# A change to a kernel

A Trainium2 kernel in raw Bass. Each change is traced through the code before it is run; then its result is given, and at the end why.

## The inputs

From the reference program:

~~~python
D_MODEL = 2048
BATCH = 1
SEQ = 256
DEPTH = 2
N_META = 16
GRID_W = 64
EPS = 1e-6
NA_HEADS = 8
NA_DIM = 128
NA_WIDTH = NA_HEADS * NA_DIM
WIN_H = 8
WIN_W = 16
NA_QB = 16
NA_KSPAN = NA_QB + WIN_W
ML_HEADS = 4
ML_QK = 128
ML_V = 256
ML_QK_WIDTH = ML_HEADS * ML_QK
ML_WIDTH = ML_HEADS * ML_V
ML_CHUNK = 64
MIX_WIDTH = NA_WIDTH + ML_WIDTH
EVEN_SIZES = (NA_WIDTH, NA_WIDTH, NA_WIDTH, ML_QK_WIDTH, ML_QK_WIDTH, ML_WIDTH, ML_WIDTH, 4 * ML_HEADS)
EVEN_IN = 3 * NA_WIDTH + 2 * ML_QK_WIDTH + 2 * ML_WIDTH + 4 * ML_HEADS
GLA_HEADS = 4
GLA_DK = 256
GLA_DV = 512
GLA_KW = GLA_HEADS * GLA_DK
GLA_VW = GLA_HEADS * GLA_DV
GLA_RANK = 16
GLA_TAU = 16.0
GLA_CHUNK = 64
ODD_SIZES = (GLA_KW, GLA_KW, GLA_VW, GLA_VW, GLA_RANK, GLA_RANK)
ODD_IN = 2 * GLA_KW + 2 * GLA_VW + 2 * GLA_RANK
D_FF = 5632
CONV_W = 3
N_EVEN = (DEPTH + 1) // 2
N_ODD = DEPTH // 2
kernel_name = 'hybrid_natten_mlstm_gla_encoder'
_drawn_inputs = setup_inputs
def setup_inputs(seed: int = 0) -> dict:
    key = jax.random.key(seed)
    ks = jax.random.split(key, 24)
    nrm = lambda kk, shape, scale: jax.random.normal(kk, shape, jnp.float32) * scale
    gain = lambda kk, shape: 1.0 + nrm(kk, shape, 0.02)
    f_bias = jnp.linspace(3.0, 6.0, ML_HEADS, dtype=jnp.float32)
    zeros_h = jnp.zeros((ML_HEADS,), jnp.float32)
    gate_offset = jnp.concatenate([zeros_h, f_bias, zeros_h, f_bias])
    return {
        'x': nrm(ks[0], (BATCH, SEQ, D_MODEL), 1.0),
        'meta_tokens': nrm(ks[1], (N_META, D_MODEL), 1.0),
        'norm_mix': gain(ks[2], (DEPTH, D_MODEL)),
        'norm_ffn': gain(ks[3], (DEPTH, D_MODEL)),
        'ab_w_in': nrm(ks[4], (N_EVEN, D_MODEL, EVEN_IN), D_MODEL ** -0.5),
        'ab_gate_bias': nrm(ks[5], (N_EVEN, 4 * ML_HEADS), 0.01) + gate_offset,
        'ab_q_gain': gain(ks[6], (N_EVEN, NA_DIM)),
        'ab_k_gain': gain(ks[7], (N_EVEN, NA_DIM)),
        'ab_rel_bias': nrm(ks[8], (N_EVEN, NA_HEADS, 2 * WIN_H - 1, 2 * WIN_W - 1), 0.02),
        'ab_ml_gain': gain(ks[9], (N_EVEN, ML_WIDTH)),
        'ab_w_out': nrm(ks[10], (N_EVEN, MIX_WIDTH, D_MODEL), MIX_WIDTH ** -0.5),
        'c_w_in': nrm(ks[11], (N_ODD, D_MODEL, ODD_IN), D_MODEL ** -0.5),
        'c_gate_up': nrm(ks[12], (N_ODD, 2, GLA_RANK, GLA_KW), GLA_RANK ** -0.5),
        'c_gate_bias': nrm(ks[13], (N_ODD, 2, GLA_KW), 0.1),
        'c_head_gain': gain(ks[14], (N_ODD, GLA_VW)),
        'c_w_out': nrm(ks[15], (N_ODD, GLA_VW, D_MODEL), GLA_VW ** -0.5),
        'ffn_w_up': nrm(ks[16], (DEPTH, D_MODEL, 2 * D_FF), D_MODEL ** -0.5),
        'ffn_conv_w': nrm(ks[17], (DEPTH, CONV_W, 2 * D_FF), CONV_W ** -0.5),
        'ffn_conv_b': nrm(ks[18], (DEPTH, 2 * D_FF), 0.01),
        'ffn_w_down': nrm(ks[19], (DEPTH, D_FF, D_MODEL), D_FF ** -0.5),
    }
def setup_inputs(seed=0):
    import zlib
    import numpy as np
    out = dict(_drawn_inputs(seed))
    spreads = {}
    factors = {'ab_q_gain': 8.0,
     'ab_k_gain': 8.0,
     'ab_rel_bias': 49.058,
     'ab_ml_gain': 5.2,
     'c_gate_bias': 2.868,
     'c_head_gain': 19.691,
     'ffn_conv_b': 5.145,
     'norm_ffn': 4.345}
    for name, (base, spread) in spreads.items():
        noise = np.random.default_rng([zlib.crc32(name.encode()), seed]).standard_normal(out[name].shape)
        drawn = base * np.exp(spread * noise) if base else spread * noise
        out[name] = __import__('jax').numpy.asarray(drawn.astype(out[name].dtype))
    for name, factor in factors.items():
        out[name] = (out[name] * factor).astype(out[name].dtype)
    return out
~~~

## The kernel

This version passes the check below. Parts that the changes do not touch are left out, as marked.

~~~python
import numpy as np
import concourse.bass as bass
from concourse import mybir
from contextlib import ExitStack
F32 = mybir.dt.float32
F32R = mybir.dt.float32r
BF16 = mybir.dt.bfloat16
U16 = mybir.dt.uint16
ALU = mybir.AluOpType
ACT = mybir.ActivationFunctionType
AX = mybir.AxisListType
P = 128
D = 2048
KT = D // P
SEQ, META = 256, 16
T = SEQ + META
Q0 = META - 2
TILES = [(0, META), (META, P), (META + P, P)]
EPS = 1e-6
GRID_W, WIN_W, WIN_H, ROWS = 64, 16, 8, SEQ // 64
NA_HEADS, ML_HEADS, GLA_HEADS = 8, 4, 4
# ... lines 22 to 29 left out
RANK = 16
NEG = -1.0e30
AB_COLS, C_COLS = 48 * P, 48 * P
GATES, LRS = 16, 2 * RANK
V_MIX, V_FFN, V_ML, V_GLA, V_QG, V_KG, V_GB = 0, 32, 64, 72, 88, 89, 90
V_N = 106
LEVELS = [("in", H) for H in (1, 2, 4, 8, 16, 32, 64)] + [("edge", META), ("edge", META + P)]
NL = len(LEVELS)
# ... lines 38 to 40 left out
    def link(self, ins):
        ins.then_inc(self.sem, 1)
        self.n += 1
        self.eng.wait_ge(self.sem, self.off + self.n)
# ... lines 45 to 55 left out
def build(nc, x, meta_tokens, norm_mix, norm_ffn, ab_w_in, ab_gate_bias, ab_q_gain, ab_k_gain,
# ... lines 57 to 93 left out
    for g, before in zip(gemms[1:], gemms):
# ... lines 95 to 99 left out
    with ctx:
        place = {"at": 16512}
        def sb(name, shape, dt=F32, at=None):
            size = int(np.prod(shape[1:])) * (2 if dt in (BF16, U16) else 4)
            if at is None:
                at = place["at"]
                place["at"] = (at + size + 31) // 32 * 32
            assert at + size <= 229344, (name, at, size)
            return nc.alloc_sbuf_tensor_at(name, shape, dt, offset=at)
# ... lines 109 to 114 left out
        ident = sb("ident", [P, P])
        ones = sb("ones", [P, P])
# ... lines 117 to 123 stand in the diff
        ntmp = sb("ntmp", [P, 4, T])
        rstd = sb("rstd", [P, T])
        zone = place["at"]
        TB = T * 4
# ... lines 128 to 130 left out
        v_tok = sb("v_tok", [P, 3, D], at=zone + 48 * TB)
        M = zone + 48 * TB + 3 * D * 4
        row_c = sb("row_c", [P, 2, T], at=M)
# ... lines 134 to 140 left out
        ml_ptm = sb("ml_ptm", [P, T], at=M + 8 * TB)
        ml_sum = sb("ml_sum", [P, T], at=M + 9 * TB)
        tail_hi = sb("tail_hi", [P, KT, LRS], F32R, at=M + 5 * TB)
        tail_lo = sb("tail_lo", [P, KT, LRS], F32R, at=M + 5 * TB + KT * LRS * 4)
# ... lines 145 to 150 stand in the diff
        den = sb("den", [P, 8], at=M + 10 * TB + 2 * SW * 4 + 2048 + 192)
        y_ml = sb("y_ml", [P, 8, T], at=zone + 32 * TB)
        q_rev = sb("q_rev", [P, NA_HEADS, 2 * P], at=zone + 24 * TB)
        sq2 = sb("sq2", [P, 2, 2, T], at=M + 2 * TB)
# ... lines 155 to 159 left out
        pt_m = sb("pt_m", [P, 2, T], at=M + 14 * TB)
        na_m = sb("na_m", [META, NA_HEADS, META], at=M + 16 * TB)
        na_mt = sb("na_mt", [META, NA_HEADS, META], at=M + 16 * TB + NA_HEADS * META * 4)
        col = sb("col", [P, 64], at=M)
# ... lines 164 to 173 stand in the diff
        g_hi, g_lo = g_both[:, :, 0, :, :], g_both[:, :, 1, :, :]
        acc = sb("acc", [P, 2, 2, T], at=zone + 2 * MT * TB)
        sg = sb("sg", [P, 2, T], at=zone + (2 * MT + 4) * TB)
        gp = sb("gp", [P, 2, T], at=zone + (2 * MT + 6) * TB)
# ... lines 178 to 183 left out
        pm = [ps[:, 4 + b, :] for b in range(4)]
        names = {}
        def S(name):
            if name not in names:
                names[name] = ctx.enter_context(nc.semaphore(name))
            return names[name]
        landed = [S(f"weights_landed{j}") for j in range(4)]
        all_sems = """const_done gain_in param_in conv_in tail_in c_tail_in meta_in gup_in hi_done split_done used bank_free u_ready conv_mid gates_done
            silu_done mid_done mid_split act_chain dve_chain pool_chain xT_done h_dve h_act par_done par_evac
# ... lines 193 to 198 stand in the diff
            gu_mm gu_x gu_ln gu_min b_done gl_kc gl_km gl_up gl_g gl_cp gl_pv gl_stored
            lmask_done out_done out_evac out_sent sel_done""".split()
        for n in all_sems:
            S(n)
        def bcast(ap, n, at=1):
# ... lines 204 to 212 left out
        HEAD_AT = [0, 11, 24, 35]
        order = sorted((HEAD_AT[hd] + 2 * i, hd, i) for hd in range(GLA_HEADS) for i in range(1 + NL))
        units = [(hd, i) for _, hd, i in order]
# ... lines 216 to 223 left out
        def half_of(ap, l, right):
            H = LEVELS[l][1]
# ... lines 226 to 228 left out
        def total_of(ap, l, right):
            H = LEVELS[l][1]
# ... lines 231 to 250 left out
            hd, e = n // 4, n % 4
            return proj[:, (2 * hd + e) if e < 2 else (8 + 2 * hd + e - 2), :]
# ... lines 253 to 260 stand in the diff
        MAKE = {t0 + k: n0 + k for t0, n0 in ((44, 0), (50, 4), (57, 8), (65, 12)) for k in range(4)}
        HIGH = {61: range(0, 4), 62: range(4, 8), 66: (8, 9), 67: (10, 11), 69: (12, 13), 70: (14, 15)}
        def before(t, table):
            return sum((len(v) if isinstance(v, tuple) else 1) for q, v in table.items() if q < t)
        NORM_V = [V_MIX, V_FFN, V_MIX + KT, V_FFN + KT]
        NORM_READY = [0, 32, 48, 80]
        NORM_EARLY = [0, 8, 12, 8]
        SOON = (0, 1, 3)
        LATE, SOON_LATE = {6: 0, 7: 1}, {5: 0, 7: 1}
        PAIR_BANK = [4 if p % 3 == 0 else 6 if p % 3 == 1 else 2 for p in range(KT // 2)]
        FETCH_AFTER = {0: 0, 2: 1, 4: 2, 6: 3}
# ... lines 272 to 277 stand in the diff
        MIX0, UNIT, PER_HEAD = 15, 3, 9
        WEIGH0 = MIX0 + 10
# ... lines 280 to 302 left out
        def _(sp):
# ... lines 304 to 318 left out
            for p in range(KT // 2):
                c0, n = 2 * p * P, 2 * P
                sp.dma_start(tok[:, 1:3, c0:c0 + n],
                             bass.AP(x.tensor, x.offset + c0, [[D, P], [P * D, 2], [1, n]])).then_inc(S(f"tok_in{p}"), 16)
# ... lines 323 to 337 left out
        def _(pool):
            chain = Chain(pool, S("pool_chain"))
            g_ = nc.gpsimd
            chain.link(g_.memset(ident[:, :], 0.0))
            g_.affine_select(out=ident[:, :], in_=ident[:, :], compare_op=ALU.not_equal, fill=1.0, base=0,
                             pattern=[[-1, P]], channel_multiplier=1).then_inc(S("const_done"), 1)
            pool.wait_ge(S("act_ready"), KT)
            pool.wait_ge(S("ss_ready"), 1)
            g_.memset(v_tok[:, 0, 1024:2048], 0.0).then_inc(S("pads"), 1)
            chain.link(g_.memset(strip[:, :, :], 0.0))
            for d in range(2):
                sgn = 1 - 2 * d
                g_.affine_select(out=strip[:, d, :], in_=strip[:, d, :], compare_op=ALU.is_ge, fill=NEG,
                                 base=sgn * (META + P), pattern=[[-sgn, SW]],
                                 channel_multiplier=sgn).then_inc(S("mask_done"), 1)
# ... lines 353 to 359 stand in the diff
            for hd in range(ML_HEADS):
                pool.wait_ge(S("po_sq"), hd + 1)
                g_.tensor_tensor(e_sq[:, 0, :], e_sq[:, 0, :], e_sq[:, 1, :], ALU.add).then_inc(S("po_sum"), 1)
            pool.wait_ge(S("ml_made"), 8)
            g_.memset(v_tok[:, 0, 0:1024], 0.0)
            g_.memset(pt_m[:, :, :], 0.0).then_inc(S("pads"), 1)
            chain.link(g_.memset(winmask[:, :], 0.0))
            for half_ in range(2):
                w = winmask[64 * half_:64 * half_ + 64, 0:GRID_W - WIN_W]
                chain.link(g_.affine_select(out=w, in_=w, compare_op=ALU.is_ge, fill=NEG,
                                            base=WIN_W // 2 - (GRID_W - 1), pattern=[[1, GRID_W - WIN_W]],
                                            channel_multiplier=1))
                w = winmask[64 * half_:64 * half_ + 64, WIN_W:GRID_W]
                chain.link(g_.affine_select(out=w, in_=w, compare_op=ALU.is_gt, fill=NEG,
                                            base=(GRID_W - 1) + WIN_W // 2 - WIN_W, pattern=[[-1, GRID_W - WIN_W]],
                                            channel_multiplier=-1))
            for b in range(4):
                chain.link(g_.memset(bias[:, b, 0:META], 0.0))
            for n in range(2 * NA_HEADS):
                pool.wait_ge(S(f"bias_in{n % 4}"), 32 * (n // 4 + 1))
                b = bias[:, n % 4, META:T].rearrange("p (r c) -> p r c", r=ROWS)
# ... lines 381 to 387 stand in the diff
                m = lmask[:, l, :]
                for d in range(2):
                    hf = m.rearrange("p (g b) -> p g b", b=2 * H)[:, :, (0 if d else H):(H if d else 2 * H)]
                    lo = H if d else 0
                    chain.link(g_.memset(hf, 1.0))
                    chain.link(g_.affine_select(out=hf, in_=hf, compare_op=ALU.is_ge, fill=0.0, base=-lo,
                                                pattern=[[-2 * H, P // (2 * H)], [0, H]], channel_multiplier=1))
# ... lines 395 to 401 stand in the diff
                g_.tensor_tensor(a[:, 0, :], a[:, 0, :], a[:, 1, :], ALU.add).then_inc(S("po_sum"), 1)
        @block.scalar
        def _(act):
            chain = Chain(act, S("act_chain"))
# ... lines 406 to 415 left out
            def load_tail(w, c0, n, o, arrived):
                act.dma_start(tail_w[:, :, o:o + n], bass.AP(w.tensor, w.offset + c0,
                              [[w.shape[1], P], [w.shape[1] * P, KT], [1, n]])).then_inc(S(arrived), 16)
# ... lines 419 to 431 left out
            def hi(g, it, s):
# ... lines 433 to 436 left out
                A(w_hi[:, s % 4, 0:kc * 256], raw[:, s % 4, 0:kc * 256], ACT.Copy).then_inc(S("hi_done"), 1)
# ... lines 438 to 480 left out
            def norm_high(n, k):
                v0 = NORM_V[n]
                if n:
                    act.wait_ge(S("bank_free"), 2 + G[NORM_BEFORE[n]]["gr0"] + k // 2 + 1)
                A(act_hi[:, k, :, :], parted(h[:, k, :]), ACT.Copy, scale=vec[:, v0 + k:v0 + k + 1]).then_inc(S("x_hi"), 1)
            def square(q):
                A(sq[:, 4 * q:4 * q + 4, :], h[:, 4 * q:4 * q + 4, :], ACT.Square).then_inc(S("sq_ready"), 1)
            def norm_early(n):
# ... lines 489 to 492 left out
                if n in SOON[1:]:
                    for q in range(2):
                        square(q)
                        yield
            def norm(n):
                g = G[NORM_BEFORE[n]]
                act.wait_ge(S("used"), 8 * (g["it0"] + g["iters"]))
# ... lines 500 to 505 stand in the diff
                    if n or q == 0:
                        square(q if n else 3)
                    yield
# ... lines 509 to 512 left out
                if n in (0, 2):
# ... lines 514 to 516 left out
                    else:
                        act.wait_ge(S("c_tail_in"), 16)
                    A(tail_hi[:, :, 0:w], tail_w[:, :, o:o + w], ACT.Copy).then_inc(S("tail_high"), 1)
# ... lines 520 to 532 stand in the diff
                    flat = conv[:, :, :, :].rearrange("p a b c -> p (a b c)")
                    A(flat[:, 0:440], pm[2][:, 0:440], ACT.Copy)
                    A(flat[:, 440:704], pm[3][:, 0:264], ACT.Copy)
                    A(vec[:, V_FFN:V_N], pm[3][:, 264 + V_FFN:264 + V_N], ACT.Copy).then_inc(S("par_evac"), 1)
                    yield
            def vt_copy(n, b):
                act.wait_ge(S("vt_done"), n + 1)
# ... lines 540 to 546 stand in the diff
                if n >= 4:
                    act.wait_ge(S("na_biased"), n - 3)
# ... lines 549 to 553 left out
            def even():
                M_ = ML_HEADS
                for t in range(EVEN_TICKS):
                    for n, b in EVEN_VT.get(t - 1, ()):
                        vt_copy(n, b)
                    if t == 1:
                        act.wait_ge(S("ml_sel"), 1)
                        act.wait_ge(S("pads"), 2)
                        for j in range(4):
                            dst = row_f[:, j // 2, :] if j % 2 else row_c[0:M_, j // 2, :]
                            ins = A(dst, pm[j][0:M_, 0:T], ACT.Copy)
                        chain.link(ins)
                    if t == 2:
                        chain.link(A(row_l[:, :, :], row_f[:, :, :], ACT.Abs))
# ... lines 568 to 573 stand in the diff
                    if t == 9:
                        act.wait_ge(S("ml_cols"), 1)
                        A(cols[:, 1:3, :, :, :].rearrange("p a b c d -> p (a b c d)"), pm[0][:, 16:48], ACT.Copy)
                        A(cols[0:META, 0, :, :, :].rearrange("p b c d -> p (b c d)"), pm[0][0:META, 0:16],
                          ACT.Copy).then_inc(S("ml_colc"), 1)
# ... lines 579 to 585 left out
                    if u is not None:
# ... lines 587 to 590 left out
                        if u == 0:
                            act.wait_ge(S("pads"), 3)
                        A(ml_ptm[0:META, t0:t0 + tn], pm[3][0:META, 2 * P:2 * P + tn], ACT.Copy)
                        A(ml_ptt[:, :, t0:t0 + tn], strided(pm[3], [[P, 2], [1, tn]]), ACT.Copy).then_inc(S("ml_ptcopied"), 1)
                    hd = at_tick(t, WEIGH0 + 1, PER_HEAD, M_)
                    if hd is not None:
                        act.wait_ge(S("ml_pv"), hd + 1)
                        A(y_ml[:, 2 * hd:2 * hd + 2, :], ps[:, 4:6, 0:T], ACT.Copy).then_inc(S("ml_stored"), 1)
# ... lines 599 to 650 left out
                    if t == META0 + 2:
                        act.wait_ge(S("nm_ptdone"), 1)
                        A(na_mt[:, :, :], pm[3][0:META, P:2 * P], ACT.Copy).then_inc(S("nm_ptcopied"), 1)
                        act.wait_ge(S("nm_ptcopied"), 1)
                    if t - 3 in NA_AT:
# ... lines 656 to 664 left out
                        A(pt[:, hd % 2, :, t0:t0 + P], strided(pm[2][:, P - 1:P], [[P, 2], [-1, P]]),
                          ACT.Copy).then_inc(S("na_ptcopied"), 1)
                    if t - 1 in WEIGH_AT:
# ... lines 668 to 671 left out
                        A(ntmp[:, hd % 4, :], pm[3][:, 0:T], ACT.Copy).then_inc(S("na_stored"), 1)
                    if t in NA_HIGH:
# ... lines 674 to 677 left out
                        A(act_hi[:, 8 + hd, :, :], parted(ntmp[:, hd % 4, :]), ACT.Copy).then_inc(S("x_hi"), 1)
# ... lines 679 to 687 left out
                    for k in Y_SPLIT.get(t, ()):
                        act.wait_ge(S("used"), 8 * (G["ml_out"]["it0"] - 1) + 5 + k // 4)
                        act.wait_ge(S("ml_made"), k + 1)
                        A(act_hi[:, k, :, :], parted(y_ml[:, k, :]), ACT.Copy).then_inc(S("x_hi"), 1)
# ... lines 692 to 695 left out
            A(vec[:, 0:V_FFN], ps[:, 2, 0:V_FFN], ACT.Copy).then_inc(S("par_evac"), 1)
# ... lines 697 to 702 left out
            def first_weights(q):
                act.wait_ge(landed[q], 16)
                A(w_hi[:, q, :], raw[:, q, :], ACT.Copy).then_inc(S("hi_done"), 1)
            def fill_odd(p):
                act.wait_ge(S("act_ready"), 2 * p + 2)
                b = PAIR_BANK[p]
                A(h[:, 2 * p:2 * p + 2, :], ps[:, b:b + 2, 0:T], ACT.Copy).then_inc(S("h_act"), 1)
# ... lines 710 to 764 left out
            def gla():
                act.wait_ge(S("bank_free"), 2 + G["v_in"]["gr0"])
                for t in range(GL_TICKS):
                    for n in GL_VT.get(t - 1, ()):
                        vt_copy(16 + n, 2 + n % 2)
                    if t - 1 in WEIGH:
# ... lines 771 to 776 stand in the diff
                        g4 = proj[:, 32 + 4 * hd:36 + 4 * hd, Q0:T]
                        A(g4, g4, ACT.Silu).then_inc(S("po_gate"), 1)
                    if t in SQUARE:
                        hd = SQUARE[t]
# ... lines 781 to 790 left out
                    if t in HEAD_AT:
                        hd = HEAD_AT.index(t)
                        if hd >= 2:
                            act.wait_ge(S("gl_g"), units.index((hd - 2, NL)) + 1)
                        A(right_of(hd, "k"), left_of(hd, "k"), ACT.Copy).then_inc(S("gl_kc"), 1)
                    if t in UNIT_AT and units[UNIT_AT[t]] in merges:
                        hd, i = units[UNIT_AT[t]]
                        m = merges.index((hd, i))
                        act.wait_ge(S("gl_up"), steps.index((hd, i - 1)) + 1)
                        if m >= 2:
                            act.wait_ge(S("gl_g"), units.index(merges[m - 2]) + 1)
# ... lines 802 to 807 left out
            def high(k):
                act.wait_ge(S("n_ready"), k + 1)
                act.wait_ge(S("used"), 8 * (G["gl_out0"]["it0"] - 1) + 5 + k // 4)
                A(act_hi[:, k, :, Q0 // 2:], parted(o_tile(k)[:, Q0:T]), ACT.Copy).then_inc(S("x_hi"), 1)
# ... lines 812 to 822 left out
            def ending():
                for t in range(8 * 4 + 6):
                    for b in range(2):
                        q = at_tick(t, 8 + 2 + 2 * b, 8, 4)
                        if q is not None:
                            n = 2 * q + b
                            act.wait_ge(S("out_done"), n + 1)
                            A(ostage[:, b, 512 * q:512 * (q + 1)], pm[n % 4][:, :], ACT.Copy).then_inc(S("out_evac"), 1)
# ... lines 831 to 835 left out
        def _(dve):
            chain = Chain(dve, S("dve_chain"))
# ... lines 838 to 845 left out
            def lo(g, it, s):
                kc = g["ks"][s % g["gs"]]
                dve.wait_ge(S("hi_done"), (it + g["it0"]) * 8 + (s + 1))
                V.tensor_tensor(w_lo[:, s % 4, 0:kc * 256], raw[:, s % 4, 0:kc * 256],
                                w_hi[:, s % 4, 0:kc * 256].bitcast(F32), ALU.subtract).then_inc(S("split_done"), 1)
            def evac(g, i, grp):
# ... lines 852 to 888 left out
                for m in range(2):
                    chain.wait(before[m])
# ... lines 891 to 904 left out
                for m in range(2):
                    k = bass.ds(i * 2 + m, 1)
                    chain.wait(high[m])
# ... lines 908 to 943 left out
            def norm_low(n, k):
                v0, base = NORM_V[n], NORM_READY[n]
                dve.wait_ge(S("x_hi"), base + k + 1)
                V.scalar_tensor_tensor(act_lo[:, k, :, :], parted(h[:, k, :]), vec[:, v0 + k:v0 + k + 1], act_hi[:, k, :, :].bitcast(F32),
                                       ALU.mult, ALU.subtract).then_inc(S("act_ready"), 1)
# ... lines 949 to 970 left out
            def norm_side(n):
                soon = n in SOON
# ... lines 973 to 979 stand in the diff
                        o, w = (0, GATES) if n == 0 else (GATES, LRS)
                        dve.wait_ge(S("tail_high"), n // 2 + 1)
# ... lines 982 to 987 stand in the diff
                yield
                if n in (0, 2):
                    w = GATES if n == 0 else LRS
                    dve.wait_ge(S("tail_done"), n // 2 + 1)
                    ins = V.tensor_tensor(tail[0:w, :], pm[1][0:w, 0:T], rstd[0:w, :], ALU.mult)
                    if n == 0:
# ... lines 994 to 999 stand in the diff
            def mix_x(u):
                hd, tt = u // 3, u % 3
# ... lines 1002 to 1035 left out
            def meta_queries():
# ... lines 1037 to 1041 left out
                V.tensor_tensor(na_m[:, :, :], na_m[:, :, :], bcast(mx, META, 2), ALU.subtract).then_inc(S("nm_max"), 1)
# ... lines 1043 to 1061 left out
            def low(hd):
                dve.wait_ge(S("x_hi"), 24 + hd + 1)
                V.tensor_tensor(act_lo[:, 8 + hd, :, :], parted(ntmp[:, hd % 4, :]), act_hi[:, 8 + hd, :, :].bitcast(F32),
                                ALU.subtract).then_inc(S("act_ready"), 1)
            def even():
                one = bass.AP(ones, 0, [[P, ML_HEADS], [0, T]])
                for t in range(EVEN_TICKS):
                    if t == 4:
# ... lines 1070 to 1073 left out
                        V.tensor_tensor(row_c[0:ML_HEADS, :, :], row_c[0:ML_HEADS, :, :], row_b[:, :, :], ALU.subtract).then_inc(S("ml_c"), 1)
                        dve.wait_ge(S("ml_c"), 1)
                    if t == 5:
                        V.tensor_tensor_scan(turn(row_m, 0), one, turn(row_c[0:ML_HEADS, :, :], 0), 0.0, ALU.mult, ALU.max)
# ... lines 1078 to 1083 stand in the diff
                    u = at_tick(t, MIX0 + 1, UNIT, 3 * ML_HEADS)
                    if u is not None:
                        mix_p(u)
                    u = at_tick(t, MIX0, UNIT, 3 * ML_HEADS)
# ... lines 1088 to 1116 left out
                    for k in Y_SPLIT.get(t, ()):
                        dve.wait_ge(S("x_hi"), KT + k + 1)
                        V.tensor_tensor(act_lo[:, k, :, :], parted(y_ml[:, k, :]), act_hi[:, k, :, :].bitcast(F32),
                                        ALU.subtract).then_inc(S("act_ready"), 1)
# ... lines 1121 to 1123 left out
            def decays():
                for q in range(8):
# ... lines 1126 to 1130 left out
                    V.scalar_tensor_tensor(b2, b2, 0.0, ge[:, :, :], ALU.min, ALU.subtract).then_inc(S("gu_min"), 1)
                    yield
            def gates_side():
                dve.wait_ge(S("act_ready"), NORM_READY[2] + KT)
                V.memset(proj[:, 0:8, 0:Q0], 0.0)
                V.memset(gup[:, :, :], 0.0).then_inc(S("gup_in"), 1)
                yield from norm_side(2)
            def gla():
                dve.wait_ge(S("lmask_done"), 14)
                dve.wait_ge(S("pads"), 5)
                def step(n):
                    hd, i = steps[n]
                    dve.wait_ge(S("gl_g"), units.index((hd, i)) + 1)
                    if i:
                        dve.wait_ge(S("gl_up"), steps.index((hd, i - 1)) + 1)
                    a = [bc[:, d, 2 * hd:2 * hd + 2, :] for d in range(2)]
                    lq, lk, rq, rk = left_of(hd, "q"), left_of(hd, "k"), right_of(hd, "q"), right_of(hd, "k")
                    if i == 0:
                        dve.wait_ge(S("b_done"), 2 * hd + 2)
                        if hd >= 2:
                            dve.wait_ge(S("gl_g"), units.index((hd - 2, NL)) + 1)
# ... lines 1152 to 1173 left out
                def take(u):
# ... lines 1175 to 1178 left out
                    if u >= 1:
                        dve.wait_ge(S("gl_cp"), u)
                    diag = strided(at_t[:, s, 0, META:META + P], [[T + P, 2], [1, P]])
                    if l is None:
                        if hd >= 2:
                            dve.wait_ge(S("gl_pv"), 4 * (hd - 1))
# ... lines 1185 to 1273 left out
        def _(pe):
            mm = nc.tensor.matmul
# ... lines 1276 to 1345 left out
            def norm_side(n):
# ... lines 1347 to 1352 left out
                mm(pm[0][:, 0:T], ones[:, :], sq[:, 0, :], start=True, stop=True).then_inc(S("ss_ready"), 1)
# ... lines 1354 to 1377 left out
            def weigh(o, v0, ptt, ptm):
                mm(o, v_tok[:, 0, v0:v0 + P], ptm, start=True, stop=False)
                mm(o, v_tok[:, 1, v0:v0 + P], ptt[:, 0, :], start=False, stop=False)
                return mm(o, v_tok[:, 2, v0:v0 + P], ptt[:, 1, :], start=False, stop=True)
            def even():
                gr = G["na_in"]["gr0"]
                for t in range(EVEN_TICKS):
                    if t == 0:
                        pe.wait_ge(S("tail_evac"), 1)
# ... lines 1387 to 1390 left out
                    if t == 8:
                        pe.wait_ge(S("ml_nm"), 1)
                        pe.wait_ge(S("ml_en"), 1)
                        for tt, (t0, tn) in enumerate(TILES):
                            for d in range(2):
                                for q, row in enumerate((row_m, row_f)):
                                    o = ((tt * 2 + d) * 2 + q) * 4
                                    ins = mm(pm[0][0:tn, o:o + 4], row[:, d, t0:t0 + tn], ident[0:4, 0:4], start=True, stop=True)
                        ins.then_inc(S("ml_cols"), 1)
# ... lines 1400 to 1412 stand in the diff
                        hd, (t0, tn) = u // 3, TILES[u % 3]
                        if u == 0:
# ... lines 1415 to 1418 left out
                        mm(pm[2][0:tn, 0:T], proj[:, 24 + hd, t0:t0 + tn], proj[:, 28 + hd, :], start=True, stop=True).then_inc(S("ml_scores"), 1)
                    hd = at_tick(t, WEIGH0, PER_HEAD, ML_HEADS)
                    if hd is not None:
                        pe.wait_ge(S("vt_copied"), 8 if hd else 4)
                        pe.wait_ge(S("ml_ptcopied"), 3 * hd + 3)
                        if hd == 0:
                            pe.wait_ge(S("ml_cbk"), ML_HEADS)
# ... lines 1426 to 1441 left out
                    if hd is not None:
                        pe.wait_ge(S("po_sum"), hd + 1)
                        mm(pm[0][:, 0:T], ones[:, :], e_sq[:, 0, :], start=True, stop=True).then_inc(S("po_ss"), 1)
                    if t - 1 in QK_AT:
# ... lines 1446 to 1449 left out
                        else:
                            pe.wait_ge(S("ml_ptcopied"), 3 * ML_HEADS)
# ... lines 1452 to 1457 left out
                    for n, b in EVEN_VT.get(t, ()):
# ... lines 1459 to 1462 left out
                        if n < 2:
                            pe.wait_ge(S("ml_cbk"), ML_HEADS)
                        elif n < 4:
                            pe.wait_ge(S("vt_copied"), n - 1)
                        elif n < 8:
                            pe.wait_ge(S("ml_stored"), 1)
                            pe.wait_ge(S("vt_copied"), n)
                        elif n < 10:
                            pe.wait_ge(S("po_rt"), ML_HEADS)
                        else:
                            pe.wait_ge(S("na_stored"), sum(1 for q in WEIGH_AT if q < t))
                            pe.wait_ge(S("vt_copied"), n)
# ... lines 1475 to 1486 left out
                    if t in NA_AT:
# ... lines 1488 to 1490 left out
                        if n < 2:
                            pe.wait_ge(S("vt_copied"), 10)
                        else:
                            pe.wait_ge(S("na_biased"), n - 1)
                        mm(pm[n % 2][:, 0:T], q_rev[:, hd, t0 - META:t0 - META + P], proj[:, 8 + hd, :], start=True, stop=True).then_inc(S("na_scores"), 1)
# ... lines 1496 to 1504 left out
                    if t in WEIGH_AT:
# ... lines 1506 to 1510 left out
                            pe.wait_ge(S("na_stored"), hd)
                        pe.wait_ge(S("vt_copied"), sum(len(v) for q, v in EVEN_VT.items() if q < t))
# ... lines 1513 to 1526 stand in the diff
                    yield
            def gram(o, l0, ln, r0, rn, L, R):
                for j in range(2):
                    ins = mm(o, L[:, j, l0:l0 + ln], R[:, j, r0:r0 + rn], start=(j == 0), stop=(j == 1))
# ... lines 1531 to 1536 left out
            def gla():
                pe.wait_ge(S("bank_free"), 2 + G["v_in"]["gr0"])
                pe.wait_ge(S("gu_x"), 8)
                for t in range(GL_TICKS):
                    if t in UNIT_AT:
                        unit(UNIT_AT[t])
                    if t in GL_VT or t in WEIGH or t in SUMMED:
                        pe.wait_ge(S("vt_copied"), 16 + before(t, GL_VT))
                        pe.wait_ge(S("gl_stored"), before(t, WEIGH))
                        pe.wait_ge(S("po_rt"), ML_HEADS + before(t, SUMMED))
                    for n in GL_VT.get(t, ()):
                        pe.wait_ge(S("bank_free"), 2 + G["v_in"]["gr0"] + n // 2 + 1)
                        vt(16 + n, ntmp[:, n % 4, :], 2 + n % 2)
                    if t in WEIGH:
# ... lines 1551 to 1557 stand in the diff
            def squares(hd):
                pe.wait_ge(S("po_sum"), 4 + hd + 1)
                mm(pm[2 + hd % 2][:, Q0:T], ones[:, :], bc[:, 0, 2 * hd, Q0:T], start=True, stop=True).then_inc(S("po_ss"), 1)
            def unit(u):
                hd, i = units[u]
                b = pm[u % 2]
                if u >= 2:
                    pe.wait_ge(S("gl_cp"), u - 1)
# ... lines 1566 to 1571 left out
                pe.wait_ge(S("gl_up"), steps.index((hd, i - 1)) + 1)
                if (hd, i) in merges:
                    pe.wait_ge(S("gl_km"), merges.index((hd, i)) + 1)
# ... lines 1575 to 1653 left out
~~~

## The check

Each version is built for the chip and then run in the instruction-level simulator with its race detector on. The run must end, and the outputs must be finite and agree with the reference within bounds. A version can fail by a data race, a semaphore race, a deadlock, NaN or inf, wrong values, a read of memory that it has not written, or a refusal by the build. The simulator fills memory that was never written with NaN and refuses most reads of bytes that still belong to an earlier tile. The race detector takes semaphore waits and drains, with what follows from them, as order. Queue order serves between TensorE's matmuls and transposes, except in the row-tile case below; on another engine it does not order a compute instruction's write after an earlier compute instruction's read, whatever the distance. It also counts as data races, when nothing orders them, two engines on one PSUM bank and 32-partition quadrant, reads included; two matmuls from different row tiles of one tiling mode into one bank and quadrant; and two Pool instructions in which different Q7 cores both read or both write the same 16 partitions, the cores being counted from each operand's start partition. A wait on an engine's compute instruction covers its earlier compute instructions. Most reads of SBUF or PSUM bytes last written under another tensor's name are refused, padding included.

## Change 1, to the kernel above

~~~diff
--- before.py
+++ after.py
@@ -117,7 +117,8 @@
         vec = sb("vec", [P, V_N])
         conv = sb("conv", [P, 2, 4, 2 * FT])
         tail_w = sb("tail_w", [P, KT, GATES + LRS])
-        lmask = sb("lmask", [P, 7, P], BF16, at=place["at"] - KT * (GATES + LRS) * 4)
+        lmask_at = place["at"] - KT * (GATES + LRS) * 4
+        lmask = sb("lmask", [P, 7, P], BF16, at=lmask_at)
         tail = sb("tail", [P, T])
         gate_b = sb("gate_b", [GATES, 1])
         eps = sb("eps", [P, 3])
@@ -145,6 +146,8 @@
         e_sq = sb("e_sq", [P, 2, T], at=M)
         e_rr = sb("e_rr", [P, T], at=M + 16 * TB)
         SW = META + 2 * P + P + META
+        sel_r = sb("sel_r", [P, ML_HEADS, P], F32R, at=zone)
+        row_r = sb("row_r", [P, 2, T], F32R, at=zone + 2 * TB)
         strip = sb("strip", [P, 2, SW], at=M + 10 * TB)
         selrow = sb("selrow", [P, ML_HEADS, P], at=M + 10 * TB + 2 * SW * 4)
         cols = sb("cols", [P, 3, 2, 2, ML_HEADS], at=M + 10 * TB + 2 * SW * 4 + 2048)
@@ -164,10 +167,15 @@
         winmask = sb("winmask", [P, GRID_W], at=M + 256)
         bc = sb("bc", [P, 2, 8, T], at=zone + 16 * TB)
         gup = sb("gup", [P, 2, 8 * P], at=zone + 32 * TB)
+        gup_r = sb("gup_r", [P, 2, 8 * P], F32R, at=zone + 64 * TB)
+        tail_r = sb("tail_r", [P, T], F32R, at=M + 3 * TB)
         ge = sb("ge", [P, 2, T], at=zone + 40 * TB)
         gl_e = proj_all[:, GE:GE + 8 * T].rearrange("p (s k j t) -> p s k j t", s=2, k=2, j=2)
         at_t = sb("at_t", [P, 2, 2, T], at=M + 8 * TB)
         at_m = sb("at_m", [P, 2, T], at=M + 12 * TB)
+        at_r = sb("at_r", [P, T], F32R, at=M + 18 * TB)
+        v_r = sb("v_r", [P, D], F32R, at=zone + 48 * TB)
+        vm = sb("vm", [META, 2, P], at=lmask_at + 7 * P * 2)
         kc = sb("kc", [P, 2, 2, T], at=M + 14 * TB)
         MT = max(PARTS)
         g_both = sb("g_both", [P, MT, 2, 2, T // 2], F32R, at=zone)
@@ -193,6 +201,7 @@
             sq_ready sq_added ss_ready rt_ready rs_ready x_hi act_ready n_ready tail_high tail_split tail_done tail_evac
             vt_done vt_copied qk_sq qk_ss qk_rt qk_ready rq_rt bias_ready
             na_scores na_biased na_max na_exp na_norm na_ptdone na_ptcopied na_pv na_stored mask_done
+            sel_copied row_high row_split gup_high gup_split tail_rhigh tail_rsplit v_low gl_ah gl_al
             nm_scores nm_max nm_exp nm_norm nm_ptdone nm_ptcopied
             pads ml_sel ml_c ml_cbk ml_ln ml_nm ml_en ml_cols ml_colc ml_cb ml_scores ml_x_done ml_w_done ml_pn ml_used
             ml_ptdone ml_ptcopied ml_pv ml_stored ml_normed ml_made po_sq po_sum po_ss po_rt po_gate
@@ -253,8 +262,9 @@
         E_ML, E_NA = list(range(32, 40)), list(range(16, 24))
         GL_TICKS = 80
         GL_VT = {4 * (k + 1): (2 * k, 2 * k + 1) for k in range(8)}
-        WEIGH = {21: 0, 22: 1, 23: 2, 25: 3, 31: 4, 33: 5, 34: 6, 35: 7, 44: 8, 45: 9, 46: 10, 47: 11,
-                 55: 12, 56: 13, 57: 14, 58: 15}
+        WEIGH = {21: 0, 22: 1, 23: 2, 25: 3, 33: 4, 34: 5, 35: 6, 36: 7, 45: 8, 46: 9, 47: 10, 48: 11,
+                 56: 12, 57: 13, 58: 14, 59: 15}
+        AT_SPLIT = {a + 2 * NL + 2: hd for hd, a in enumerate(HEAD_AT)}
         SQUARE = {26: 0, 37: 1, 49: 2, 60: 3}
         SUMMED = {t + 1: hd for t, hd in SQUARE.items()}
         SILU = {42: 0, 48: 1, 56: 2, 64: 3}
@@ -272,6 +282,7 @@
         NORM_BEFORE = [None, "na_out", "down02", "gl_out1"]
         VT_COL = [1024 + P * n for n in range(8)] + [P * n for n in range(8)] + [P * n for n in range(16)]
         EVEN_TICKS = 104
+        ROW_LO = 32
         EVEN_VT = {17: ((0, 0), (1, 1)), 18: ((2, 0), (3, 1)), 27: ((4, 1),), 28: ((5, 1),), 29: ((6, 1),), 30: ((7, 1),),
                    78: ((8, 0), (9, 1)), 87: ((10, 3),), 88: ((11, 3),), 89: ((12, 3),), 94: ((13, 3),), 98: ((14, 3),), 99: ((15, 3),)}
         CB0 = 10
@@ -353,7 +364,9 @@
             pool.wait_ge(S("par_evac"), 2)
             g_.memset(row_c[:, :, :], 0.0).then_inc(S("pads"), 1)
             chain.link(g_.memset(selrow[:, :, :], 0.0))
-            g_.affine_select(out=selrow[:, :, :], in_=selrow[:, :, :], compare_op=ALU.not_equal, fill=1.0, base=0,
+            chain.link(g_.affine_select(out=selrow[:, :, :], in_=selrow[:, :, :], compare_op=ALU.not_equal, fill=1.0, base=0,
+                                        pattern=[[-1, ML_HEADS], [0, P]], channel_multiplier=1))
+            g_.affine_select(out=selrow[:, :, :], in_=selrow[:, :, :], compare_op=ALU.not_equal, fill=1.0, base=-ROW_LO,
                              pattern=[[-1, ML_HEADS], [0, P]], channel_multiplier=1).then_inc(S("sel_done"), 1)
             pool.wait_ge(S("ml_cols"), 1)
             g_.memset(ml_ptm[:, :], 0.0).then_inc(S("pads"), 1)
@@ -381,7 +394,8 @@
                 g_.tensor_tensor(b, b, bcast(winmask[:, :], ROWS), ALU.add).then_inc(S("bias_ready"), 1)
             pool.wait_ge(S("ss_ready"), 3)
             g_.memset(at_m[:, :, :], 0.0)
-            g_.memset(v_tok[:, 0, :], 0.0).then_inc(S("pads"), 1)
+            g_.memset(at_r[:, :].bitcast(F32), 0.0)
+            g_.memset(v_r[:, :].bitcast(F32), 0.0).then_inc(S("pads"), 1)
             pool.wait_ge(S("tail_done"), 2)
             for l in range(7):
                 H = LEVELS[l][1]
@@ -395,7 +409,20 @@
                     g_.affine_select(out=hf, in_=hf, compare_op=ALU.is_ge, fill=0.0, base=lo + H - 1,
                                      pattern=[[2 * H, P // (2 * H)], [0, H]],
                                      channel_multiplier=-1).then_inc(S("lmask_done"), 1)
-            for hd in range(GLA_HEADS):
+            for t in range(GL_TICKS):
+                for n in GL_VT.get(t - 1, ()):
+                    pool.wait_ge(S("vt_copied"), 16 + n + 1)
+                    c = VT_COL[16 + n]
+                    g_.tensor_tensor(v_r[32:32 + META, c:c + P], vm[:, n % 2, :], v_r[0:META, c:c + P].bitcast(F32),
+                                     ALU.subtract).then_inc(S("v_low"), 1)
+                if t in AT_SPLIT:
+                    hd = AT_SPLIT[t]
+                    pool.wait_ge(S("gl_ah"), hd + 1)
+                    g_.tensor_tensor(at_r[64:64 + META, Q0:T], at_m[0:META, hd % 2, Q0:T], at_r[0:META, Q0:T].bitcast(F32),
+                                     ALU.subtract).then_inc(S("gl_al"), 1)
+                if t not in SQUARE:
+                    continue
+                hd = SQUARE[t]
                 pool.wait_ge(S("po_sq"), 4 + hd + 1)
                 a, b = bc[:, 0, 2 * hd:2 * hd + 2, Q0:T], bc[:, 1, 2 * hd:2 * hd + 2, Q0:T]
                 chain.link(g_.tensor_tensor(a, a, b, ALU.add))
@@ -500,6 +527,10 @@
                 for k in range(NORM_EARLY[n], KT):
                     norm_high(n, k)
             def norm_side(n):
+                if n == 2:
+                    act.wait_ge(S("gup_in"), 1)
+                    for j in range(2):
+                        act.dma_start(gup[RANK * j:RANK * (j + 1), j, :], c_gate_up[0, j]).then_inc(S("gup_in"), 16)
                 for q in range(2 if n in SOON[1:] else 0, 4):
                     if n == 0:
                         load_more(q)
@@ -520,13 +551,20 @@
                 if n in SOON[1:]:
                     yield
                 if n == 2:
-                    act.wait_ge(S("gup_in"), 1)
-                    for j in range(2):
-                        act.dma_start(gup[RANK * j:RANK * (j + 1), j, :], c_gate_up[0, j]).then_inc(S("gup_in"), 16)
+                    act.wait_ge(S("gup_in"), 33)
+                    A(gup_r[:, :, :], gup[:, :, :], ACT.Copy).then_inc(S("gup_high"), 1)
                 yield
+                if n == 2:
+                    A(gup_r[2 * LRS:3 * LRS, :, :], gup[0:LRS, :, :], ACT.Copy)
                 act.wait_ge(S("ss_ready"), n + 1)
                 A(rstd[:, :], pm[0][:, 0:T], ACT.Sqrt, bias=eps[:, 0:1], scale=1.0 / D).then_inc(S("rt_ready"), 1)
                 yield
+                if n == 2:
+                    act.wait_ge(S("tail_evac"), 2)
+                    A(tail_r[:, :], tail[:, :], ACT.Copy).then_inc(S("tail_rhigh"), 1)
+                    act.wait_ge(S("tail_rhigh"), 1)
+                    A(tail_r[LRS:2 * LRS, :], tail[0:LRS, :], ACT.Copy).then_inc(S("tail_rhigh"), 1)
+                    yield
                 if n == 0:
                     yield
                     act.wait_ge(S("par_done"), 2)
@@ -540,7 +578,14 @@
                 if n in (0, 8, 16):
                     act.wait_ge(S("pads"), {0: 1, 8: 4, 16: 5}[n])
                 c = VT_COL[n]
-                A(v_tok[0:META, 0, c:c + P], pm[b][0:META, 2 * P:3 * P], ACT.Copy)
+                if n < 16:
+                    A(v_tok[0:META, 0, c:c + P], pm[b][0:META, 2 * P:3 * P], ACT.Copy)
+                else:
+                    if n >= 18:
+                        act.wait_ge(S("v_low"), n - 17)
+                    A(v_r[0:META, c:c + P], pm[b][0:META, 2 * P:3 * P], ACT.Copy)
+                    A(v_r[64:64 + META, c:c + P], pm[b][0:META, 2 * P:3 * P], ACT.Copy)
+                    A(vm[:, n % 2, :], pm[b][0:META, 2 * P:3 * P], ACT.Copy)
                 A(v_tok[:, 1:3, c:c + P], strided(pm[b], [[P, 2], [1, P]]), ACT.Copy).then_inc(S("vt_copied"), 1)
             def load_bias(n):
                 hd, qt = n // 2, n % 2
@@ -568,6 +613,12 @@
                         chain.link(A(row_l[:, :, :], row_l[:, :, :], ACT.Exp, scale=-1.0))
                     if t == 3:
                         A(row_l[:, :, :], row_l[:, :, :], ACT.Ln, bias=1.0).then_inc(S("ml_ln"), 1)
+                    if t == 4:
+                        act.wait_ge(S("sel_done"), 1)
+                        A(sel_r[:, :, :], selrow[:, :, :], ACT.Copy).then_inc(S("sel_copied"), 1)
+                    if t == 6:
+                        act.wait_ge(S("ml_c"), 1)
+                        A(row_r[:, :, :], row_c[:, :, :], ACT.Copy).then_inc(S("row_high"), 1)
                     if t == 7:
                         act.wait_ge(S("ml_nm"), 1)
                         A(row_f[:, :, :], row_l[:, :, :], ACT.Exp).then_inc(S("ml_en"), 1)
@@ -771,6 +822,15 @@
                         n = WEIGH[t - 1]
                         act.wait_ge(S("gl_pv"), n + 1)
                         A(o_tile(n)[:, Q0:T], pm[2 + n % 2][:, Q0:T], ACT.Copy).then_inc(S("gl_stored"), 1)
+                    if t in AT_SPLIT:
+                        hd = AT_SPLIT[t]
+                        act.wait_ge(S("gl_cp"), units.index((hd, NL)) + 1)
+                        if hd:
+                            act.wait_ge(S("gl_pv"), 4 * hd)
+                        else:
+                            act.wait_ge(S("pads"), 5)
+                        A(at_r[0:META, Q0:T], at_m[0:META, hd % 2, Q0:T], ACT.Copy)
+                        A(at_r[32:32 + META, Q0:T], at_m[0:META, hd % 2, Q0:T], ACT.Copy).then_inc(S("gl_ah"), 1)
                     if t in SILU:
                         hd = SILU[t]
                         act.wait_ge(S("bank_free"), 2 + G["v_in"]["gr0"] + 8 + 2 * (hd + 1))
@@ -973,7 +1033,7 @@
                 for t in range(5 if soon else 6):
                     if 2 - soon <= t < 5 - 2 * soon:
                         sum_squares(n, t - 1 + 2 * soon)
-                    if t == 4 - soon:
+                    if t == (4 - soon if n else 2):
                         sum_squares(n, 4)
                         sum_squares(n, 5)
                     if t == (5 if n else 4) and n in (0, 2):
@@ -982,6 +1042,10 @@
                         V.tensor_tensor(tail_lo[:, :, 0:w], tail_w[:, :, o:o + w], tail_hi[:, :, 0:w].bitcast(F32),
                                         ALU.subtract).then_inc(S("tail_split"), 1)
                     yield
+                if n == 2:
+                    dve.wait_ge(S("gup_high"), 1)
+                    V.tensor_tensor(gup_r[LRS:2 * LRS, :, :], gup[0:LRS, :, :], gup_r[0:LRS, :, :].bitcast(F32),
+                                    ALU.subtract).then_inc(S("gup_split"), 1)
                 dve.wait_ge(S("rt_ready"), n + 1)
                 V.reciprocal(rstd[:, :], rstd[:, :]).then_inc(S("rs_ready"), 1)
                 dve.wait_ge(S("rs_ready"), n + 1)
@@ -994,6 +1058,10 @@
                         link(ins)
                         ins = V.tensor_scalar(tail[0:w, :], tail[0:w, :], gate_b[:, :], None, ALU.add)
                     ins.then_inc(S("tail_evac"), 1)
+                    if n == 2:
+                        dve.wait_ge(S("tail_rhigh"), 1)
+                        V.tensor_tensor(tail_r[2 * LRS:3 * LRS, :], tail[0:LRS, :], tail_r[0:LRS, :].bitcast(F32),
+                                        ALU.subtract).then_inc(S("tail_rsplit"), 1)
                     yield
             def turn(ap, d):
                 return ap[:, d, ::-1] if d else ap[:, d, :]
@@ -1078,6 +1146,10 @@
                         link(V.tensor_tensor_scan(turn(row_m, 1), one, turn(row_c[0:ML_HEADS, :, :], 1), 0.0, ALU.mult, ALU.max))
                         link(V.scalar_tensor_tensor(row_l[:, :, :], row_b[:, :, :], -1.0, row_m[:, :, :], ALU.mult, ALU.subtract))
                         V.tensor_scalar(row_m[:, :, :], row_m[:, :, :], -1.0, None, ALU.mult).then_inc(S("ml_nm"), 1)
+                    if t == 7:
+                        dve.wait_ge(S("row_high"), 1)
+                        V.tensor_tensor(row_r[ROW_LO:ROW_LO + ML_HEADS, :, :], row_c[0:ML_HEADS, :, :],
+                                        row_r[0:ML_HEADS, :, :].bitcast(F32), ALU.subtract).then_inc(S("row_split"), 1)
                     if t == MIX0:
                         dve.wait_ge(S("ml_colc"), 1)
                         dve.wait_ge(S("mask_done"), 2)
@@ -1400,13 +1472,13 @@
                     hd = at_tick(t, CB0, 1, ML_HEADS)
                     if hd is not None:
                         if hd == 0:
-                            pe.wait_ge(S("sel_done"), 1)
-                            pe.wait_ge(S("ml_c"), 1)
+                            pe.wait_ge(S("sel_copied"), 1)
+                            pe.wait_ge(S("row_split"), 1)
                             pe.wait_ge(S("ml_colc"), 1)
                         else:
                             pe.wait_ge(S("ml_cbk"), hd)
                         for d in range(2):
-                            ins = mm(pm[d][:, 0:T], selrow[:, hd, :], row_c[:, d, :], start=True, stop=True)
+                            ins = mm(pm[d][:, 0:T], sel_r[:, hd, :], row_r[:, d, :], start=True, stop=True)
                         ins.then_inc(S("ml_cb"), 1)
                     u = at_tick(t, MIX0, UNIT, 3 * ML_HEADS)
                     if u is not None:
@@ -1513,14 +1585,15 @@
                         weigh(pm[3][:, 0:T], hd * P, pt[:, hd % 2], pt_m[:, hd % 2, :]).then_inc(S("na_pv"), 1)
                     yield
             def decays():
-                pe.wait_ge(S("tail_evac"), 2)
-                pe.wait_ge(S("gup_in"), 33)
+                pe.wait_ge(S("gup_split"), 1)
+                pe.wait_ge(S("tail_rhigh"), 2)
+                pe.wait_ge(S("tail_rsplit"), 1)
                 for q in range(8):
                     j, k = q % 2, 2 * (q // 2)
                     if q >= 2:
                         pe.wait_ge(S("gu_x"), q - 1)
                     for m in range(2):
-                        ins = mm(pm[2 * (q % 2) + m][:, 0:T], gup[:, j, (k + m) * P:(k + m + 1) * P], tail[:, :], start=True, stop=True)
+                        ins = mm(pm[2 * (q % 2) + m][:, 0:T], gup_r[:, j, (k + m) * P:(k + m + 1) * P], tail_r[:, :], start=True, stop=True)
                     ins.then_inc(S("gu_mm"), 1)
                     yield
                     yield
@@ -1551,7 +1624,12 @@
                         n = WEIGH[t]
                         hd = n // 4
                         pe.wait_ge(S("gl_cp"), units.index((hd, NL)) + 1)
-                        weigh(pm[2 + n % 2][:, Q0:T], n * P, at_t[:, hd % 2, :, Q0:T], at_m[:, hd % 2, Q0:T]).then_inc(S("gl_pv"), 1)
+                        o, v0 = pm[2 + n % 2][:, Q0:T], n * P
+                        for j in range(2):
+                            mm(o, v_tok[:, 1 + j, v0:v0 + P], at_t[:, hd % 2, j, Q0:T], start=(j == 0), stop=False)
+                        pe.wait_ge(S("gl_al"), hd + 1)
+                        pe.wait_ge(S("v_low"), n + 1)
+                        mm(o, v_r[:, v0:v0 + P], at_r[:, Q0:T], start=False, stop=True).then_inc(S("gl_pv"), 1)
                     if t in SUMMED:
                         squares(SUMMED[t])
                     yield
~~~

### Trace

1. Hunks in order.
 - `lmask_at` names the old address; `vm` is placed behind `lmask`.
 - `sel_r`, `row_r` go at `zone`; `gup_r` at `zone + 64 * TB`; `tail_r` at `M + 3 * TB`; `at_r` at `M + 18 * TB`; `v_r` over `v_tok[:, 0, :]`.
 - Ten semaphores are added.
 - `WEIGH` ticks move; `AT_SPLIT` and `ROW_LO` appear.
 - Pool: a second `selrow` diagonal, memsets of `at_r`/`v_r`, a tick loop with `v_low`, `gl_al` and the squares.
 - ACT: earlier `gup` DMA, copies to `gup_r`, `tail_r`, `v_r`, `vm`, `sel_r`, `row_r`, `at_r`.
 - DVE: earlier sums for n = 0, `gup_split`, `tail_rsplit`, `row_split`.
 - PE: F32R operands in three places.

2. Addresses. TB = 1088. `sel_r` takes 4·128·4 = 2048 bytes, below `row_r` at 2176, which ends at 4·TB. `v_r` is 8192 bytes, exactly `v_tok[:, 0, :]`. `gup_r` runs from zone+69632 to zone+77824, while M = zone+76800, so it covers `v_tok[:, 2]` and M..M+1024. `tail_r` at M+3264 is clear of it. `vm`: 1792+1024 = 2816, inside the 3072 bytes of `tail_w`. `at_r` ends at M+19·TB, one TB beyond `kc`; the total needs lines left out, and an overflow would meet the `assert`.

3. Rows. `selrow` gets ones at p = h and, through base −32, at p = 32+h; the first select is now linked, so the second reads settled data. ACT waits `sel_done` and writes all of `sel_r`. It then waits `ml_c` and writes all 128 partitions of `row_r`; `row_c` was wholly zeroed by Pool, so rows 4 to 127 are zeros. DVE waits `row_high` and writes rows 32..35 with the remainder. Both inputs start at partition 0, the output at 32. PE waits `row_split`, which implies `row_high`; `sel_copied` is waited too. The product is hi + lo against exact ones.

4. Do other writers own zone..zone+4·TB in ticks 4 to 14? The evacuation order of "na_in" is not printed, so whether `proj` tiles 0 to 3 land there meanwhile stays open. No printed line shows a collision.

5. `gup`. DVE memset gives `gup_in` 1, ACT waits 1, two DMAs bring 33, ACT waits 33. The wait for 1 sits before the DMAs on the issuing queue, so only the memset can meet it. The memset needs `act_ready` 64, whose last `x_hi` come from `norm` on ACT, ahead of `norm_side`: no ring there.

6. The parts: `gup_r` 0:32 high, 32:64 low, 64:96 high; `tail_r` 0:32 high, 32:64 high, 64:96 low. The sum is hi·hi + lo·hi + hi·lo. Rows 96 up in `gup_r` are zeros, and `tail` was already read on all partitions.

7. Is `A(gup_r[2 * LRS:3 * LRS, :, :], ...)` unordered with the whole-tensor copy before it? Both are ACT writes, with a `yield` between and no wait on `gup_high`. For `tail_r` a `wait_ge(S("tail_rhigh"), 1)` stands there. The check denies queue order to a write after a read; this is a write after a write on one engine, and the Trainium skill's PSUM page calls the ScalarE queue strict FIFO, which concerns issue. It stays a modest risk. For readers, PE waits `tail_rhigh` 2, a later ACT instruction, which covers both writes; DVE touches only 0:64, after `gup_high`.

8. Can ACT's `wait_ge(S("tail_evac"), 2)` ring? DVE reaches that increment after `rt_ready`, `rs_ready` and `tail_done`; ACT has given `rt_ready` one tick before. The DVE step may be about a tick later than ACT's, and interleaved `lo` waits on `hi_done`. How the gemm and side steps alternate, and whether the lines left out in ACT's `norm_side` yield, is not shown, so a ring cannot be derived.

9. The n = 0 sums: with soon = 1, t = 1 gives sum 2, t = 2 gives sum 3 and then 4 and 5. The order on DVE is as before; only yields shift.

10. `vt_copy`, n = 16: ACT waits pads 5. Pool increments it on the `v_r` memset, after those of `at_m` and `at_r`, so all three are covered. Slot reuse at n = 18: `v_low` ≥ 1, so index 0 is read; at n = 31: ≥ 14, so index 13 is read. `vm` lies on old `tail_w`; its last readers precede `tail_done` 2, and PE's `vt` follows `gu_x` 8. PE's reads of `gup_r` likewise precede the `v_tok[:, 1:3]` writes over it.

11. `v_r` bands 0, 32, 64 hold hi, lo, hi; `at_r` hi, hi, lo: again three products. All other rows are zeros under the same names. Pool's output on 32:48 comes from core 0 and the memset's from core 2; `pads` to `vt_copied` to Pool's wait orders them. The same holds for `at_r` through `gl_ah`.

12. `AT_SPLIT` = {20, 31, 44, 55}. `WEIGH` starts heads at 21, 33, 45, 56. At 31 ACT waits `gl_pv` 4, given by ticks 21, 22, 23, 25; at 44 it waits 8, last at 36; at 55, 12, last at 48. Each weigh waits `gl_al`, so `gl_pv` also proves Pool has finished reading `at_r` and `at_m`. DVE's `gl_pv` 4·(hd−1) frees the `at_m` slot.

13. Pool ring? Its tick t waits on ACT's ticks up to t: vt at t−1, split, square. ACT asks only for `v_low` of earlier ticks, e.g. at 33 for 13 and 14, made at 29. Squares at 26, 37, 49, 60 follow stores at 26, 37, 49, 60; head 0 had that spacing already. `po_sum` still comes in head order.

14. PSUM: weighs on pm[2], pm[3] wait `gl_stored`, `vt_copied`, `po_rt`. VT at 32 and weigh at 33 are parted by `vt_copied` 32. The third matmul continues with start=False on the same columns, and no other group opens in that bank meanwhile.

15. Weighing: nothing printed fails for certain. The riskiest new access is the overlapping `gup_r` write, whose readers are closed by `pe.wait_ge(S("tail_rhigh"), 2)`. The open points are `sel_r` at `zone`, the cross-engine tick of `tail_evac`, and the limit at M+19·TB. A pass is the likelier forecast; failing that, a race.

Verdict before the run: it passes the check (chance of passing: 64 in 100).

### Result

The version failed with a data race.

~~~text
RaceCondition: Single-core race (core 0)
WRITE(gup_r_103) without proper synchronization with prior op WRITE(gup_r_103) which is Activation instruction #873, but this WRITE is only synchronized with Activation instructions through #866.
Prior Instruction I-3868 : ACT Activation wait:S[gup_in]>=33 out=[dt.float32r@gup_r_103_set:[[2048, 128], [1, 2048]]] in=[dt.float32@gup_102_set:[[2048, 128], [1, 2048]], 0, 1, 0] func=ActivationFunctionType.Copy  update:S[gup_high]++1
Current Instruction I-3872 : ACT Activation out=[dt.float32r@gup_r_103_set+131072:[[2048, 32], [1, 2048]]] in=[dt.float32@gup_102_set:[[2048, 32], [1, 2048]], 0, 1, 0] func=ActivationFunctionType.Copy 
~~~

## Trying a fix

Step 7 of the trace named this pair: I-3868, Activation #873, writes all of `gup_r`, and I-3872 rewrites partitions 64 to 95 while synchronized only through #866. A repair must order the second copy after `gup_high`, as `tail_rhigh` already orders the like pair on `tail_r`.

~~~diff
--- before.py
+++ after.py
@@ -556,4 +556,5 @@
                 yield
                 if n == 2:
+                    act.wait_ge(S("gup_high"), 1)
                     A(gup_r[2 * LRS:3 * LRS, :, :], gup[0:LRS, :, :], ACT.Copy)
                 act.wait_ge(S("ss_ready"), n + 1)
~~~

The whole copy raises `gup_high` to 1 on completion, so the added wait puts the band copy after it. The count comes from an earlier instruction of the same queue, so no ring arises, and no bytes are added. DVE touches partitions 0 to 63 only, and `tail_rhigh` at 2 still covers PE. What may remain hidden is the wait for `tail_evac` on ACT, whose tick against DVE rests on left-out lines, and the later weighing. A pass is likelier. Chance of passing: 70 in 100.

The patched version failed with a data race.

~~~text
RaceCondition: Serialization hazard (Pool instruction with Q7 core 0 writing SBUF partitions 32-47 then Pool instruction with Q7 core 2 writing SBUF partitions 32-47): the earlier instruction is Pool instruction #105 and engine Pool is only synchronized with Pool instructions through #103 when the current instruction issues; two Q7 cores both reading, or both writing, the same 16 SBUF partitions at the same time can corrupt data and hang the Pool engine (seen on trn2 hardware). Make the Pool engine wait for the earlier instruction's completion before it issues the current one.
Earlier instruction:
I-1997 :  PL TensorTensor wait:S[vt_copied]>=28 out=[dt.float32r@v_r_109_set+66944:[[2048, 16], [1, 128]]] in=[dt.float32@vm_110_set+128:[[256, 16], [1, 128]], dt.float32@v_r_109_set+1408:[[2048, 16], [1, 128]]] op=AluOpType.subtract  update:S[v_low]++1
Current instruction:
[cut]
~~~

### A second try, on top of the first

The first fault is gone: the `gup_r` pair no longer shows, and another fault appears. Pool #105, I-1997, waits `vt_copied` 28 and starts at column 1408, or 11·128, so it is `v_low` n = 11 at tick 25. Starting at partition 32, its operand puts core 0 on 32-47. The current instruction is cut; the next in Pool's order is the first add of `SQUARE` tick 26, which starts at partition 0 and gives core 2 those partitions. ACT's wait of `n - 17` proves only `v_low` 10, hence #103. Step 11 considered only the memset. `gl_al` writes 64-79 likewise. Pool must wait for both counts before the add: `before(t, GL_VT)` and `hd + 1`. The unlinked add giving `po_sum` needs a wait too, before later band writes.

~~~diff
--- before.py
+++ after.py
@@ -424,8 +424,11 @@
                     continue
                 hd = SQUARE[t]
+                pool.wait_ge(S("v_low"), before(t, GL_VT))
+                pool.wait_ge(S("gl_al"), hd + 1)
                 pool.wait_ge(S("po_sq"), 4 + hd + 1)
                 a, b = bc[:, 0, 2 * hd:2 * hd + 2, Q0:T], bc[:, 1, 2 * hd:2 * hd + 2, Q0:T]
                 chain.link(g_.tensor_tensor(a, a, b, ALU.add))
                 g_.tensor_tensor(a[:, 0, :], a[:, 0, :], a[:, 1, :], ALU.add).then_inc(S("po_sum"), 1)
+                pool.wait_ge(S("po_sum"), 4 + hd + 1)
         @block.scalar
         def _(act):
~~~

At ticks 26, 37, 49 and 60 Pool has issued 12, 16, 16 and 16 `v_low` increments and one to four of `gl_al`, so each wait is met by its own earlier instructions and no ring arises. `po_sum` starts from four, so 5 to 8 fit. Band writes and whole-partition adds are then ordered both ways. A later fault in the weighing or the final outputs may remain; a pass is likelier. Chance of passing: 77 in 100.

The patched version passed the check.

The run confirms that both races are gone and that the outputs agree; it was not run on a chip. The added waits are real order, so they cure both faults and keep the whole change. The `gl_al` and `po_sum` waits were not tested alone, so "must wait for both counts" and "needs a wait too" are unproven. ACT waits `gl_pv` for the head's last weigh before its `SQUARE` step, and PE waits `gl_al` before that weigh; if the lines left out raise `po_sq` in that step, as it seems, `po_sq` already brings `gl_al`. For the `v_low` writes after a sum, PE's later `vt` already waits for `po_rt`.

## Why change 1 failed

The check takes semaphore waits and drains, with what follows from them, as order; issue order on ACT does not order a write after an earlier overlapping write. Before the change `gup_r` did not exist, and PE read `gup` itself.

The second rule stands in the check's text: different Q7 cores may not both read, or both write, the same 16 partitions without order, and cores count from each operand's start. Before the change, Pool made no band writes among its square sums.

For `gup_r` the order matters for values: the whole copy leaves zeros in the band, so if it landed last, the product with the low part of `tail_r` would vanish. Whether a chip could do that is unclear: the Trainium skill calls ScalarE strict FIFO (PSUM — Partial Sum Buffer), yet says that back-to-back ACTIVATEs overlap by about 93 ns (ScalarE: Activation LUTs).

The trace in hindsight. Step 7 went wrong. It saw the exact pair and no wait on `gup_high` between, then called it "a modest risk" because the given rule spoke of a write after a read, and answered with the readers' wait. That wait orders the readers after both writes; it does not order the writes with each other. The printed sibling showed the need: `act.wait_ge(S("tail_rhigh"), 1)` stands between the two `tail_r` copies. Step 15 repeated that closure, and its "nothing printed fails for certain" was false: both copies and the missing wait are printed.

Step 11 was incomplete: it compared Pool's cores only with the memset, not with the `bc` sums of the `SQUARE` ticks. The slot wait of `vt_copy` lags the newest `v_low` by two, so it could not cover the last subtractions before a sum. The second run showed that race, and the patched version orders the sums after them. The message's current instruction is cut; that it is the first `bc` sum follows from Pool's printed order.

Step 2 was loose on one point, without effect on the result: `gup_r` starts 1024 bytes into `v_tok[:, 2]`, so it covers only the rest of it.

To carry over. When a change adds two overlapping writes on one engine other than TensorE, look for a wait or a drain, direct or through other engines, that orders the second after the first; a wait in a later reader orders only that reader. When it adds Pool reads or writes that start at another partition, compare their cores with those of every Pool instruction that no such order separates from them.
